# A change to a kernel

A Trainium2 kernel in Tile. Each change is traced through the code before it is run; then its result is given, and at the end why.

## The inputs

From the reference program:

~~~python
D_MODEL = 2048
BATCH = 1
SEQ = 256
DEPTH = 1
DEC_BATCH = 1
DEC_SEQ = 32
PAST_LEN = 256
CHUNK = 64
MIX_WIDTH = D_MODEL
GLA_WIDTH = MIX_WIDTH // 2
FOX_WIDTH = MIX_WIDTH - GLA_WIDTH
GLA_HEADS = 4
GLA_DV = GLA_WIDTH // GLA_HEADS
GLA_DK = GLA_DV // 2
GLA_RANK = 16
GLA_TAU = 16.0
FOX_HD = 128
FOX_HEADS = FOX_WIDTH // FOX_HD
FOX_QBLK = 128
D_FF = 4 * D_MODEL
EPS = 1e-6
PROJ_SIZES = (GLA_HEADS * GLA_DK, GLA_HEADS * GLA_DK, GLA_WIDTH, GLA_RANK, GLA_WIDTH,
              FOX_WIDTH, FOX_WIDTH, FOX_WIDTH, FOX_HEADS)
PROJ_WIDTH = 2 * GLA_HEADS * GLA_DK + 2 * GLA_WIDTH + GLA_RANK + 3 * FOX_WIDTH + FOX_HEADS
kernel_name = "hymba_gla_fox_stream_step"
_drawn_inputs = setup_inputs
def setup_inputs(seed: int = 0) -> dict:
    key = jax.random.key(seed)
    ks = jax.random.split(key, 20)
    def nrm(k, shape, scale=1.0):
        return jax.random.normal(k, shape, jnp.float32) * scale
    def gain(k, shape):
        return 1.0 + 0.05 * jax.random.normal(k, shape, jnp.float32)
    return {
        "x_prompt": nrm(ks[0], (BATCH, SEQ, D_MODEL)),
        "x_sample": nrm(ks[1], (DEC_BATCH, DEC_SEQ, D_MODEL)),
        "cache_fox_k": nrm(ks[2], (DEPTH, DEC_BATCH, PAST_LEN, FOX_HEADS, FOX_HD)),
        "cache_fox_v": nrm(ks[3], (DEPTH, DEC_BATCH, PAST_LEN, FOX_HEADS, FOX_HD)),
        "cache_fox_logf": jax.nn.log_sigmoid(nrm(ks[4], (DEPTH, DEC_BATCH, PAST_LEN, FOX_HEADS)) + 2.0),
        "state_gla": nrm(ks[5], (DEPTH, DEC_BATCH, GLA_HEADS, GLA_DK, GLA_DV), 0.5),
        "g_mix_pre": gain(ks[6], (DEPTH, D_MODEL)),
        "w_in": nrm(ks[7], (DEPTH, D_MODEL, PROJ_WIDTH), D_MODEL ** -0.5),
        "w_gla_gate_up": nrm(ks[8], (DEPTH, GLA_RANK, GLA_HEADS * GLA_DK), GLA_RANK ** -0.5),
        "b_gla_gate": nrm(ks[9], (DEPTH, GLA_HEADS * GLA_DK), 0.1),
        "b_fox_f": nrm(ks[10], (DEPTH, FOX_HEADS), 0.1),
        "g_gla_onorm": gain(ks[11], (DEPTH, GLA_WIDTH)),
        "w_out": nrm(ks[12], (DEPTH, MIX_WIDTH, D_MODEL), MIX_WIDTH ** -0.5),
        "g_mix_post": gain(ks[13], (DEPTH, D_MODEL)),
        "g_mlp_pre": gain(ks[14], (DEPTH, D_MODEL)),
        "w_mlp_up": nrm(ks[15], (DEPTH, D_MODEL, D_FF), D_MODEL ** -0.5),
        "w_mlp_down": nrm(ks[16], (DEPTH, D_FF, D_MODEL), D_FF ** -0.5),
        "g_mlp_post": gain(ks[17], (DEPTH, D_MODEL)),
    }
def setup_inputs(seed=0):
    import zlib
    import numpy as np
    out = dict(_drawn_inputs(seed))
    spreads = {}
    factors = {}
    for name, (base, spread) in spreads.items():
        noise = np.random.default_rng([zlib.crc32(name.encode()), seed]).standard_normal(out[name].shape)
        drawn = base * np.exp(spread * noise) if base else spread * noise
        out[name] = __import__('jax').numpy.asarray(drawn.astype(out[name].dtype))
    for name, factor in factors.items():
        out[name] = (out[name] * factor).astype(out[name].dtype)
    return out
~~~

## The kernel

This version passes the check below. Parts that the changes do not touch are left out, as marked.

~~~python
from collections import deque
from contextlib import ExitStack, nullcontext
import concourse.bass as bass
import concourse.tile as tile
from concourse import bass_utils, mybir
from concourse._compat import with_exitstack
F32 = mybir.dt.float32
F32R = mybir.dt.float32r
I32 = mybir.dt.int32
AF = mybir.ActivationFunctionType
ALU = mybir.AluOpType
AX = mybir.AxisListType
P = 128
D = 2048
KT = D // P
SEQ = 256
DEC = 32
PAST = 256
T = SEQ + DEC
CHUNK = 64
GH, DK, DV = 4, 128, 256
RANK = 16
TAU = 16.0
FH, HD = 8, 128
DFF = 4 * D
EPS = 1e-6
NEG = 1e30
C_QG, C_KG, C_VG, C_LR, C_RG, C_QF, C_KF, C_VF, C_FL = 0, 512, 1024, 2048, 2064, 3088, 4112, 5136, 6160
FL0 = 96
CW = 512
WARM = 8
KP = 2
NO = CW // P
NP = KT // KP
# ... lines 35 to 42 left out
):
    nc = tc.nc
    V, S, G, PE = nc.vector, nc.scalar, nc.gpsimd, nc.tensor
    const = ctx.enter_context(tc.tile_pool(name="const", bufs=1))
    actp = ctx.enter_context(tc.tile_pool(name="actp", bufs=1))
    resp = ctx.enter_context(tc.tile_pool(name="resp", bufs=1))
    wst = ctx.enter_context(tc.tile_pool(name="wst", bufs=4))
    wsp = ctx.enter_context(tc.tile_pool(name="wsp", bufs=4))
    dram = ctx.enter_context(tc.tile_pool(name="dram", bufs=1, space=bass.MemoryType.DRAM))
    ps = ctx.enter_context(tc.tile_pool(name="ps", bufs=4, space=bass.MemoryType.PSUM))
    with tc.high_priority():
        S.preload_act_table_set("natural_log_exp_and_others")
    def soon(offset=400):
        return tc.high_priority(offset=min(offset, tc.cur_priority))
    def accum():
        return ps.tile([P, 512], F32, name="acc", tag="acc", bufs=4)
    def aux():
        return ps.tile([P, 512], F32, name="aux", tag="aux", bufs=4)
    ones = const.tile([P, P], F32, name="ones")
    ones_r = const.tile([P, P], F32R, name="ones_r")
    eps_t = const.tile([P, 1], F32, name="eps_t")
    ident = const.tile([P, P], F32, name="ident")
# ... lines 65 to 71 left out
    vrow = const.tile([80, P], F32, name="vrow")
# ... lines 73 to 78 left out
    vec = const.tile([P, 80], F32, name="vec")
    def columns(a, b):
        pv = aux()
        PE.transpose(out=pv[:, a:b], in_=vrow[a:b, :], identity=ident[a:b, a:b])
        V.tensor_copy(out=vec[:, a:b], in_=pv[:, a:b])
    def vcol(nm, k):
        return vec[:, rows[nm] + k:rows[nm] + k + 1]
# ... lines 86 to 90 left out
    for g in range(2):
        z_order += [("qf", g, C_QF + g * CW), ("kf", g, C_KF + g * CW), ("vf", g, C_VF + g * CW)]
    z_order += [("rg", 0, C_RG), ("rg", 1, C_RG + CW)]
    for nm, i, c0 in z_order:
        chunks.append((Wi[:, c0:c0 + CW], high_first if (nm, i) == ("rg", 1) else low_first))
    nz = len(z_order)
    NC = D // CW
    for j in range(NC):
        chunks.append((w_out[0][:, j * CW:(j + 1) * CW], high_first))
    NB = DFF // D
    for b in range(NB):
        for j in range(NC):
            chunks.append((w_up[0][:, b * D + j * CW:b * D + (j + 1) * CW], low_first))
        for j in range(NC):
            chunks.append((w_down[0][b * D:(b + 1) * D, j * CW:(j + 1) * CW], low_first))
    staged, sent, ready = {}, {}, {}
    def stage(i):
        if i >= NP * len(chunks) or i in staged:
            return
        src, order = chunks[i // NP]
        k0 = order[i % NP] * KP
        st = wst.tile([P, KP, CW], F32, name="wstage", tag="wstage")
        n = 1 if i == 0 else KP
        with soon() if i >= NP else nullcontext():
            for a in range(0, KP, n):
                sent[i] = nc.sync.dma_start(out=st[:, a:a + n, :], in_=src[(k0 + a) * P:(k0 + a + n) * P, :]
                                            .rearrange("(k p) c -> p k c", p=P))
        staged[i] = st
    def split(i):
        if i >= NP * len(chunks) or i in ready:
            return
        stage(i)
        st = staged[i]
        hi = wsp.tile([P, KP, CW], F32R, name="whi", tag="whi")
        lo = wsp.tile([P, KP, CW], F32R, name="wlo", tag="wlo")
        with soon() if i >= NP else nullcontext():
            n = 1 if i == 0 else KP
            for a in range(0, KP, n):
                S.copy(out=hi[:, a:a + n, :], in_=st[:, a:a + n, :])
                V.tensor_tensor(out=lo[:, a:a + n, :], in0=st[:, a:a + n, :], in1=hi[:, a:a + n, :].bitcast(F32),
                                op=ALU.subtract)
        ready[i] = hi, lo
    background = deque()
    def tick(n=1):
        for _ in range(n):
            for _ in range(len(background)):
                g = background.popleft()
                r = next(g, None)
                if r is not None:
                    background.append(g)
                if r is not False:
                    break
    def drain():
        while background:
            tick()
    def gemm(ci, a_hi, a_lo, steps=1):
        accs = [accum() for _ in range(NO)]
        for p in range(NP):
# ... lines 149 to 154 left out
            for o in range(NO):
                sl = slice(o * P, (o + 1) * P)
                out = accs[o][:, 0:T]
                for kk in range(KP):
                    k = chunks[ci][1][p] * KP + kk
                    PE.matmul(out=out, lhsT=hi[:, kk, sl], rhs=a_hi[k], start=(p == 0 and kk == 0), stop=False)
                    PE.matmul(out=out, lhsT=hi[:, kk, sl], rhs=a_lo[k], start=False, stop=False)
                    PE.matmul(out=out, lhsT=lo[:, kk, sl], rhs=a_hi[k], start=False,
                              stop=(p == NP - 1 and kk == KP - 1))
            tick(steps)
        return accs
    def act_tiles():
        hi = [actp.tile([P, T], F32R, name=f"ah{k}", tag=f"ah{k}") for k in range(KT)]
        lo = [actp.tile([P, T], F32R, name=f"al{k}", tag=f"al{k}") for k in range(KT)]
        return hi, lo
    def rstd(tile_, ms, n, out):
        v, r, t = tile_(), tile_(), tile_()
        S.activation(out=r, in_=ms, func=AF.Ln, scale=1.0 / n, bias=eps_t)
        V.tensor_scalar(out=v, in0=ms, scalar1=1.0 / n, scalar2=EPS, op0=ALU.mult, op1=ALU.add)
        S.activation(out=r, in_=r, func=AF.Exp, scale=-0.5)
        V.scalar_tensor_tensor(out=t, in0=r, scalar=-0.5, in1=v, op0=ALU.mult, op1=ALU.mult)
        V.tensor_tensor(out=t, in0=t, in1=r, op=ALU.mult)
        V.scalar_tensor_tensor(out=out, in0=t, scalar=1.5, in1=r, op0=ALU.add, op1=ALU.mult)
    def tok_tile():
        return const.tile([P, 3], F32, name="tok", tag="tok", bufs=4)
    def broadcast_tokens(r, out):
        for t in range(3):
            n = P if t < 2 else DEC
            PE.matmul(out=out[:, t * P:t * P + n], lhsT=r[0:n, t:t + 1].broadcast_to([n, P]), rhs=ident[0:n, 0:n],
                      start=True, stop=True)
    def token_sums(pn, parts):
        for i, sq in enumerate(parts):
            last = i == len(parts) - 1
            with ExitStack() as high:
                if not last:
                    high.enter_context(soon())
                PE.matmul(out=pn[:, 0:1], lhsT=sq[:, 0:P], rhs=ones[:, 0:1], start=(i == 0), stop=False)
                for c in range(4):
                    PE.matmul(out=pn[32 * c:32 * c + DEC, 2:3], lhsT=sq[:, SEQ:T], rhs=ones[:, 0:1],
                              start=False, stop=False)
                PE.matmul(out=pn[:, 1:2], lhsT=sq[:, P:SEQ], rhs=ones[:, 0:1], start=False, stop=last)
    csc = dram.tile([FH, SEQ + PAST + DEC], F32, name="csc")
    xT = [resp.tile([P, T], F32, name=f"xT{k}", tag=f"r{k}") for k in range(KT)]
    rstd0 = const.tile([P, T], F32, name="rstd0")
    with ExitStack() as zc:
        zp = zc.enter_context(tc.tile_pool(name="zp", bufs=1))
        def t288():
            return zp.tile([P, T], F32, name="t288", tag="t288", bufs=13)
        def t384():
            return fox["pool"].tile([P, 384], F32, name="t384", tag="t384", bufs=4)
        h_hi, h_lo = act_tiles()
        xc = ExitStack()
        xin = xc.enter_context(tc.tile_pool(name="xin", bufs=1))
        xw = (256, 256, 512, 512, 512)
        xs = xin.tile([DEC, D], F32, name="xs")
        xn, xo, c0 = [], [], 0
        with tc.high_priority():
            S.dma_start(out=vrow[0:16, :], in_=vectors[0][2])
            for i, w in enumerate(xw):
                xi = xin.tile([P, 2, w], F32, name=f"xn{i}")
                nc.sync.dma_start(out=xi, in_=x_prompt[0][:, c0:c0 + w].rearrange("(t p) c -> p t c", p=P))
                if i < 2:
                    cs = slice(0, 512) if i == 0 else slice(512, D)
                    S.dma_start(out=xs[:, cs], in_=x_sample[0, :, cs])
                if i < 4:
                    stage(i)
                xn.append(xi)
                xo += [(i, c) for c in range(0, w, P)]
                c0 += w
        with tc.issue_after(ident_made.ins):
            for a, n, src in vectors[1:]:
                G.dma_start(out=vrow[a:a + n, :], in_=src)
        ssq = xin.tile([P, 3, len(xw)], F32, name="ssq")
        V.memset(ssq, 0.0)
        junk = xin.tile([P, 512], F32, name="junk", tag="junk")
        def add_input(q):
            for i in ((0, 1), (2,), (3,), (4,))[q]:
                for t in range(2):
                    S.activation(out=junk[:, 0:xw[i]], in_=xn[i][:, t, :], func=AF.Square,
                                 accum_out=ssq[:, t, i:i + 1])
            S.activation(out=junk[0:DEC, :], in_=xs[:, q * 512:(q + 1) * 512], func=AF.Square,
                         accum_out=ssq[0:DEC, 2, q:q + 1])
        def warm_up():
            w = aux()
            for _ in range(WARM):
                PE.matmul(out=w[:, 0:P], lhsT=ones, rhs=ones, start=True, stop=True)
        warm_up()
        columns(0, 16)
        for k in range(KT):
            px = aux()
            xi, c0 = xn[xo[k][0]], xo[k][1]
            for t in range(2):
                PE.transpose(out=px[:, t * P:(t + 1) * P], in_=xi[:, t, c0:c0 + P], identity=ident)
            PE.transpose(out=px[:, SEQ:T], in_=xs[:, k * P:(k + 1) * P], identity=ident[0:DEC, 0:DEC])
            g = vcol("pre", k)
            S.activation(out=h_hi[k], in_=px[:, 0:T], func=AF.Copy, scale=g)
            V.scalar_tensor_tensor(out=h_lo[k], in0=px[:, 0:T], scalar=g, in1=h_hi[k].bitcast(F32),
                                   op0=ALU.mult, op1=ALU.subtract)
            V.tensor_copy(out=xT[k], in_=px[:, 0:T])
            if k % KP == KP - 1:
                split(k // KP)
            if k % 4 == 3:
                add_input(k // 4)
        def input_norm():
            ms = tok_tile()
            V.tensor_reduce(out=ms, in_=ssq, axis=AX.X, op=ALU.add)
            r = tok_tile()
            rstd(tok_tile, ms, D, r)
            pb = aux()
            broadcast_tokens(r, pb)
            V.tensor_copy(out=rstd0, in_=pb[:, 0:T])
            columns(0, r0)
        def evac(acc, scale=1.0):
            z = zp.tile([P, T], F32, name="zt", tag="zt", bufs=22)
            with soon():
                V.scalar_tensor_tensor(out=z, in0=acc[:, 0:T], scalar=scale, in1=rstd0, op0=ALU.mult, op1=ALU.mult)
            return z
        z = {}
# ... lines 273 to 277 left out
        glp = glc.enter_context(tc.tile_pool(name="glp", bufs=1))
        def o_tile(k, name="oT"):
            return zp.tile([P, T], F32, name=f"{name}{k}", tag=f"oT{k}")
        oT = [o_tile(k) for k in range(8)]
        wsm = zp.tile([P, KT, RANK + FH], F32, name="wsm")
        bfx = zp.tile([P, 1], F32, name="bfx")
        clf = zp.tile([P, 2, FL0 + FH], F32, name="clf")
        G.memset(clf, 0.0)
        with nc.allow_non_contiguous_dma(reason="narrow columns"), tc.issue_after(sent[NP].ins):
            nc.sync.dma_start(out=wsm[:, :, 0:RANK], in_=Wi[:, C_LR:C_LR + RANK].rearrange("(k p) c -> p k c", p=P))
            nc.sync.dma_start(out=wsm[:, :, RANK:], in_=Wi[:, C_FL:C_FL + FH].rearrange("(k p) c -> p k c", p=P))
            nc.sync.dma_start(out=bfx[FL0:FL0 + FH, :], in_=b_fox.rearrange("o h -> h o"))
            nc.sync.dma_start(out=clf[:, :, FL0:], in_=cache_logf[0, 0].rearrange("(t p) h -> p t h", p=P))
        pick = zp.tile([P, P], F32, name="pick")
        G.memset(pick, 0.0)
        for at, c0, n in ((0, 0, RANK), (32, 0, RANK), (64, 0, RANK), (FL0, RANK, FH)):
            for q in range(4):
                G.tensor_tensor(out=pick[:, at:at + n], in0=pick[:, at:at + n],
                                in1=ident[:, 32 * q + c0:32 * q + c0 + n], op=ALU.add)
        wgu = glp.tile([P, GH * DK], F32, name="wgu")
        wgr = glp.tile([P, GH * DK], F32R, name="wgr")
        G.memset(wgr.bitcast(F32), 0.0)
        for q in (0, 32, 64):
            S.dma_start(out=wgu[q:q + RANK, :], in_=w_gate_up[0])
            S.copy(out=wgr[q:q + RANK, :], in_=wgu[q:q + RANK, :])
        V.tensor_tensor(out=wgr[32:32 + RANK, :], in0=wgu[32:32 + RANK, :], in1=wgr[32:32 + RANK, :].bitcast(F32),
                        op=ALU.subtract)
        am = glp.tile([P, P], F32, name="am")
        G.memset(am, 1.0)
        G.affine_select(out=am, in_=am, compare_op=ALU.is_ge, fill=0.0, base=0, pattern=[[1, P]],
                        channel_multiplier=-1)
        G.memset(am[0:CHUNK, CHUNK:P], 0.0)
        smask = glp.tile([P, T], F32, name="smask")
        G.memset(smask, 1.0)
        for n in range(5):
            G.memset(smask[:, n * CHUNK:n * CHUNK + 1], 0.0)
        att_t = [glp.tile([P, 2, P], F32, name=f"att{i}") for i in range(GH)]
        ats_t = [glp.tile([DEC, DEC], F32, name=f"ats{i}") for i in range(GH)]
        for i in range(GH):
            G.memset(att_t[i], 0.0)
            G.memset(ats_t[i], 0.0)
        zr = glp.tile([P, T], F32R, name="zr")
        G.memset(zr.bitcast(F32), 0.0)
        def log_sigmoid(out, in_, bias, n0, n1, w, pool_t):
            e, u, l = pool_t(), pool_t(), pool_t()
            sl = (slice(n0, n1), slice(0, w))
            S.activation(out=e[sl], in_=in_, func=AF.Abs, bias=bias)
            S.activation(out=e[sl], in_=e[sl], func=AF.Exp, scale=-1.0)
            V.tensor_scalar(out=u[sl], in0=e[sl], scalar1=1.0, scalar2=None, op0=ALU.add)
            S.activation(out=l[sl], in_=u[sl], func=AF.Ln)
            V.scalar_tensor_tensor(out=u[sl], in0=u[sl], scalar=-1.0, in1=e[sl], op0=ALU.add, op1=ALU.subtract)
            V.tensor_tensor(out=l[sl], in0=l[sl], in1=u[sl], op=ALU.subtract)
            V.tensor_scalar(out=u[sl], in0=in_, scalar1=bias, scalar2=0.0, op0=ALU.add, op1=ALU.min)
            V.tensor_tensor(out=out, in0=u[sl], in1=l[sl], op=ALU.subtract)
        FL = slice(FL0, FL0 + FH)
        lf = zp.tile([P, T], F32, name="lf")
        cc = zp.tile([P, SEQ + PAST + DEC], F32, name="cc")
        cq = zp.tile([P, 2, FH], F32, name="cq")
        cqs = zp.tile([P, 2], F32, name="cqs")
        cS = zp.tile([P, 2, PAST + DEC], F32, name="cS")
        def small_tile():
            wr = wsp.tile([P, KT, 32], F32, name="wr", tag="whi")
            G.memset(wr, 0.0)
            V.tensor_tensor(out=wr[:, :, 0:RANK + FH], in0=wsm,
                            in1=vec[:, 0:KT].unsqueeze(2).broadcast_to([P, KT, RANK + FH]), op=ALU.mult)
            acc = aux()
            for k in range(KT):
                q = 32 * (k % 4)
                PE.matmul(out=acc[q:q + 32, 0:T], lhsT=wr[:, k, :], rhs=xT[k], start=(k < 4), stop=(k >= KT - 4))
            zq = t288()
            V.tensor_tensor(out=zq, in0=acc[:, 0:T], in1=rstd0, op=ALU.mult)
            zs = aux()
            PE.matmul(out=zs[:, 0:T], lhsT=pick, rhs=zq, start=True, stop=True)
            for q in (0, 32):
                S.copy(out=zr[q:q + RANK, :], in_=zs[q:q + RANK, 0:T])
            rs = slice(64, 64 + RANK)
            S.copy(out=zr[rs, :], in_=zs[rs, 0:T])
            V.tensor_tensor(out=zr[rs, :], in0=zs[rs, 0:T], in1=zr[rs, :].bitcast(F32), op=ALU.subtract)
            log_sigmoid(lf[FL, :], zs[FL, 0:T], bfx[FL, :], FL0, FL0 + FH, T, t288)
            pl = aux()
            for t in range(3):
                n = P if t < 2 else DEC
                PE.transpose(out=pl[0:n, t * FH:(t + 1) * FH], in_=lf[FL, t * P:t * P + n],
                             identity=ident[FL, FL])
            ln = zp.tile([P, 3, FH], F32, name="ln")
# ... lines 363 to 374 left out
            V.tensor_tensor_scan(out=cc[FL, 0:SEQ], data0=on[FL, 0:SEQ], data1=lf[FL, 0:SEQ], initial=0.0,
                                 op0=ALU.mult, op1=ALU.add)
            V.tensor_tensor_scan(out=cc[FL, SEQ:SEQ + PAST], data0=on[FL, 0:PAST], data1=cl[FL, 0:PAST],
                                 initial=0.0, op0=ALU.mult, op1=ALU.add)
            V.tensor_tensor_scan(out=cc[FL, SEQ + PAST:], data0=on[FL, 0:DEC], data1=lf[FL, SEQ:T],
                                 initial=cc[FL, SEQ + PAST - 1:SEQ + PAST], op0=ALU.mult, op1=ALU.add)
            G.dma_start(out=csc, in_=cc[FL, :])
            pq = aux()
# ... lines 383 to 385 left out
            for g in range(2):
                for h in range(4):
                    hp = slice(32 * h, 32 * h + DEC)
                    row = csc[4 * g + h:4 * g + h + 1, :]
                    G.dma_start(out=cS[hp, g, :], in_=row[:, SEQ:].broadcast_to([DEC, PAST + DEC]))
                    with nc.allow_non_contiguous_dma(reason="a column"):
                        G.dma_start(out=cqs[hp, g:g + 1], in_=row[:, SEQ + PAST:].rearrange("o q -> q o"))
            for h in range(4):
                hp = slice(32 * h, 32 * h + DEC)
                G.affine_select(out=cS[hp, :, PAST:], in_=cS[hp, :, PAST:], compare_op=ALU.is_ge, fill=NEG, base=0,
                                pattern=[[0, 2], [-1, DEC]], channel_multiplier=1)
        def to_tokens(src, dst):
            pt = aux()
            for t in range(3):
                n = P if t < 2 else DEC
                PE.transpose(out=pt[0:n, t * P:(t + 1) * P], in_=src[:, t * P:t * P + n], identity=ident)
            S.copy(out=dst[:, 0:2, :], in_=pt[:, 0:2 * P].rearrange("p (t c) -> p t c", c=P))
            S.copy(out=dst[0:DEC, 2, :], in_=pt[0:DEC, 2 * P:3 * P])
        def gla_head(h):
            pg = aux()
            PE.matmul(out=pg[:, 0:T], lhsT=wgr[:, h * DK:(h + 1) * DK], rhs=zr, start=True, stop=True)
            qT, kT = z["qg", 0][h], z["kg", 0][h]
            b = t288()
            log_sigmoid(b, pg[:, 0:T], vcol("bg", h), 0, P, T, t288)
            V.tensor_tensor_scan(out=b, data0=smask, data1=b, initial=0.0, op0=ALU.mult, op1=ALU.add)
            e1, e2, e3 = t288(), o_tile(8 + h, "ki"), o_tile(12 + h, "ke")
            bl = b[:, 0:SEQ].rearrange("p (n c) -> p n c", c=CHUNK)
            G.tensor_tensor(out=e3[:, 0:SEQ].rearrange("p (n c) -> p n c", c=CHUNK),
                            in0=bl[:, :, CHUNK - 1:CHUNK].broadcast_to([P, 4, CHUNK]), in1=bl, op=ALU.subtract)
            G.tensor_tensor(out=e3[:, SEQ:T], in0=b[:, T - 1:T].broadcast_to([P, DEC]), in1=b[:, SEQ:T],
                            op=ALU.subtract)
            S.activation(out=e1, in_=b, func=AF.Exp, scale=1.0 / TAU)
            S.activation(out=e2, in_=b, func=AF.Exp, scale=-1.0 / TAU)
            S.activation(out=e3, in_=e3, func=AF.Exp, scale=1.0 / TAU)
            dec = glp.tile([P, 5], F32, name="dec", tag="dec", bufs=GH)
            G.tensor_copy(out=dec[:, 0:4], in_=e1[:, CHUNK - 1:SEQ:CHUNK])
            G.tensor_copy(out=dec[:, 4:5], in_=e1[:, T - 1:T])
            qi, ki, ke = t288(), e2, e3
            V.scalar_tensor_tensor(out=qi, in0=qT, scalar=DK ** -0.5, in1=e1, op0=ALU.mult, op1=ALU.mult)
            V.tensor_tensor(out=ki, in0=kT, in1=e2, op=ALU.mult)
            G.tensor_tensor(out=ke, in0=kT, in1=e3, op=ALU.mult)
            yield True
            pa = aux()
            for t in range(3):
                n = P if t < 2 else DEC
                sl = slice(t * P, t * P + n)
                PE.matmul(out=pa[0:n, sl], lhsT=ki[:, sl], rhs=qi[:, sl], start=True, stop=True)
            at, ats = att_t[h], ats_t[h]
            V.copy_predicated(out=at, mask=am.bitcast(I32).unsqueeze(1).broadcast_to([P, 2, P]),
                              data=pa[:, 0:SEQ].rearrange("p (t c) -> p t c", c=P))
            V.copy_predicated(out=ats, mask=am[0:DEC, 0:DEC].bitcast(I32), data=pa[0:DEC, SEQ:T])
            kN = glp.tile([P, 3, DK], F32, name="kNg", tag="kNg", bufs=GH)
            to_tokens(ke, kN)
            s_in = glp.tile([P, DV], F32, name="s_in", tag="s_in", bufs=GH)
            S.dma_start(out=s_in, in_=state_gla[0, 0, h])
            yield True
            while ("vg", h // 2) not in z:
                yield False
            vN = glp.tile([P, 3, DV], F32, name="vNg", tag="vNg", bufs=2)
            for j in range(2):
                to_tokens(z["vg", h // 2][2 * (h % 2) + j], vN[:, :, j * P:(j + 1) * P])
            yield True
            st = [None]
            for n in range(5):
                lo_ = (n % 2) * CHUNK
                rs, t = (slice(lo_, lo_ + CHUNK), n // 2) if n < 4 else (slice(0, DEC), 2)
                if n % 2 == 0:
                    pk = aux()
                c = slice(n % 2 * DV, n % 2 * DV + DV)
                PE.matmul(out=pk[:, c], lhsT=kN[rs, t, :], rhs=vN[rs, t, :], start=True, stop=True)
                s = glp.tile([P, DV], F32, name="gst", tag="gst", bufs=7)
                if n == 0:
                    V.tensor_copy(out=s, in_=pk[:, c])
                else:
                    V.scalar_tensor_tensor(out=s, in0=st[n] if n < 4 else s_in, scalar=dec[:, n:n + 1],
                                           in1=pk[:, c], op0=ALU.mult, op1=ALU.add)
                st.append(s)
            G.dma_start(out=st_p[0, 0, h], in_=st[4])
            G.dma_start(out=st_s[0, 0, h], in_=st[5])
            yield True
            sq = [t288(), t288()]
            for j in range(2):
                o = aux()
                vs = slice(j * P, (j + 1) * P)
                for t in range(2):
                    PE.matmul(out=o[:, t * P:(t + 1) * P], lhsT=vN[:, t, vs], rhs=at[:, t, :],
                              start=(t == 0), stop=False)
                PE.matmul(out=o[:, SEQ:T], lhsT=vN[0:DEC, 2, vs], rhs=ats, start=False, stop=False)
                for n in range(1, 4):
                    cs = slice(n * CHUNK, (n + 1) * CHUNK)
                    PE.matmul(out=o[:, cs], lhsT=st[n][:, vs], rhs=qi[:, cs], start=False, stop=False)
                PE.matmul(out=o[:, SEQ:T], lhsT=s_in[:, vs], rhs=qi[:, SEQ:T], start=False, stop=True)
                S.activation(out=sq[j], in_=o[:, 0:T], func=AF.Square)
                V.tensor_copy(out=oT[2 * h + j], in_=o[:, 0:T])
            G.tensor_tensor(out=sq[0], in0=sq[0], in1=sq[1], op=ALU.add)
            yield True
            pn = aux()
            hi, lo = (zp.tile([P, T], F32R, name="sqr", tag="t288", bufs=13) for _ in range(2))
            S.copy(out=hi, in_=sq[0])
            V.tensor_tensor(out=lo, in0=sq[0], in1=hi.bitcast(F32), op=ALU.subtract)
            PE.matmul(out=pn[:, 0:T], lhsT=ones_r, rhs=hi, start=True, stop=False)
            PE.matmul(out=pn[:, 0:T], lhsT=ones_r, rhs=lo, start=False, stop=True)
            r = t288()
            rstd(t288, pn[:, 0:T], DV, r)
            for j in range(2):
                k = 2 * h + j
                V.scalar_tensor_tensor(out=oT[k], in0=oT[k], scalar=vcol("on", k), in1=r,
                                       op0=ALU.mult, op1=ALU.mult)
            yield True
        fox = {}
        def fox_group(g):
            hs = slice(4 * g * HD, (4 * g + 4) * HD)
            kc = fox["pool"].tile([P, 2, 4 * HD], F32, name="kc", tag="kc")
            vc = fox["pool"].tile([P, 2, 4 * HD], F32, name="vc", tag="vc")
            S.dma_start(out=kc, in_=cache_k[0, 0].rearrange("(t p) h d -> p t (h d)", p=P)[:, :, hs])
            S.dma_start(out=vc, in_=cache_v[0, 0].rearrange("(t p) h d -> p t (h d)", p=P)[:, :, hs])
            cP = fox["pool"].tile([P, 4, SEQ], F32, name="cP", tag="cP")
            G.dma_start(out=cP, in_=csc[4 * g:4 * g + 4, 0:SEQ].unsqueeze(0).broadcast_to([P, 4, SEQ]))
            cD = fox["pool"].tile([P, 4, P], F32, name="cD", tag="cD")
            for o, i in ((cD, cP[:, :, 0:P]), (cP[:, :, P:SEQ], cP[:, :, P:SEQ])):
                G.affine_select(out=o, in_=i, compare_op=ALU.is_ge, fill=NEG, base=0, pattern=[[0, 4], [-1, P]],
                                channel_multiplier=1)
            kN = fox["pool"].tile([P, 3, 4 * HD], F32, name="kN", tag="kN")
            vN = fox["pool"].tile([P, 3, 4 * HD], F32, name="vN", tag="vN")
            fox.update(kc=kc, vc=vc, cP=cP, cD=cD, kN=kN, vN=vN, heads=0)
        def fox_head(g, j):
            h = 4 * g + j
            qT, kT = z["qf", g][j], z["kf", g][j]
            hs = slice(j * HD, (j + 1) * HD)
            kN, vN = fox["kN"][:, :, hs], fox["vN"][:, :, hs]
            cP, cD = fox["cP"], fox["cD"]
            pa = aux()
# ... lines 518 to 520 left out
            mx = zp.tile([P, 2], F32, name="mx", tag="mx", bufs=3)
            sm = zp.tile([P, 2], F32, name="sm", tag="sm", bufs=3)
            pT = t384()
            blocks = ((slice(0, P), cD), (slice(P, P + SEQ), cP))
            for i, (bs, ck) in enumerate(blocks):
                V.scalar_tensor_tensor(out=s[:, bs], in0=pa[:, bs], scalar=cq[:, i, h:h + 1], in1=ck[:, j, :],
                                       op0=ALU.add, op1=ALU.subtract)
                V.tensor_reduce(out=mx[:, i:i + 1], in_=s[:, bs], axis=AX.X, op=ALU.max, negate=True)
                S.activation(out=s[:, bs], in_=s[:, bs], func=AF.Exp, bias=mx[:, i:i + 1],
                             accum_out=sm[:, i:i + 1])
            V.reciprocal(out=sm, in_=sm)
            for i, (bs, _) in enumerate(blocks):
                G.tensor_scalar_mul(out=s[:, bs], in0=s[:, bs], scalar1=sm[:, i:i + 1])
            to_tokens(kT, kN)
            yield True
            pp = aux()
            for i in range(3):
                PE.transpose(out=pp[:, i * P:(i + 1) * P], in_=s[:, i * P:(i + 1) * P], identity=ident)
            V.tensor_copy(out=pT, in_=pp[:, 0:384])
            yield True
            while ("vf", g) not in z:
                yield False
            to_tokens(z["vf", g][j], vN)
            fox["heads"] += 1
            yield True
            po = aux()
            PE.matmul(out=po[:, 0:SEQ], lhsT=vN[:, 0, :], rhs=pT[:, 0:SEQ], start=True, stop=False)
            PE.matmul(out=po[:, P:SEQ], lhsT=vN[:, 1, :], rhs=pT[:, SEQ:384], start=False, stop=True)
            S.copy(out=oT[8 + h][:, 0:SEQ], in_=po[:, 0:SEQ])
            yield True
        def fox_sample(g):
            keys = []
            for j in range(4):
                hs = slice(j * HD, (j + 1) * HD)
                pk = aux()
                for t in range(2):
                    PE.transpose(out=pk[:, t * P:(t + 1) * P], in_=fox["kc"][:, t, hs], identity=ident)
                kcT = t288()
                S.copy(out=kcT[:, 0:PAST], in_=pk[:, 0:PAST])
                S.copy(out=kcT[:, PAST:T], in_=z["kf", g][j][:, SEQ:T])
                keys.append(kcT)
                yield True
            ps_ = aux()
            for j in range(4):
                PE.matmul(out=ps_[32 * j:32 * j + DEC, 0:T], lhsT=z["qf", g][j][:, SEQ:T], rhs=keys[j],
                          start=True, stop=True)
            s = t288()
            mx = zp.tile([P, 1], F32, name="mxs", tag="mxs", bufs=2)
            sm = zp.tile([P, 1], F32, name="sms", tag="sms", bufs=2)
            V.scalar_tensor_tensor(out=s, in0=ps_[:, 0:T], scalar=cqs[:, g:g + 1], in1=cS[:, g, :],
                                   op0=ALU.add, op1=ALU.subtract)
            V.tensor_reduce(out=mx, in_=s, axis=AX.X, op=ALU.max, negate=True)
            S.activation(out=s, in_=s, func=AF.Exp, bias=mx, accum_out=sm)
            V.reciprocal(out=sm, in_=sm)
            V.tensor_scalar_mul(out=s, in0=s, scalar1=sm)
            yield True
            pp = aux()
            for t in range(3):
                n = P if t < 2 else DEC
                PE.transpose(out=pp[0:n, t * P:(t + 1) * P], in_=s[:, t * P:t * P + n], identity=ident)
            pT = t384()
            V.tensor_copy(out=pT[:, 0:2 * P], in_=pp[:, 0:2 * P])
            V.tensor_copy(out=pT[0:DEC, 2 * P:384], in_=pp[0:DEC, 2 * P:384])
            yield True
            while fox["heads"] < 4:
                yield False
            po = aux()
            for j in range(4):
                hs = slice(j * HD, (j + 1) * HD)
                os_ = slice(DEC * j, DEC * j + DEC)
                for t in range(2):
                    PE.matmul(out=po[:, os_], lhsT=fox["vc"][:, t, hs], rhs=pT[:, t * P + 32 * j:t * P + 32 * j + DEC],
                              start=(t == 0), stop=False)
                PE.matmul(out=po[:, os_], lhsT=fox["vN"][0:DEC, 2, hs], rhs=pT[0:DEC, 2 * P + 32 * j:2 * P + 32 * j + DEC],
                          start=False, stop=True)
                S.copy(out=oT[8 + 4 * g + j][:, SEQ:T], in_=po[:, os_])
            hd = slice(4 * g, 4 * g + 4)
            for dst_p, dst_s, src in ((fk_p, fk_s, fox["kN"]), (fv_p, fv_s, fox["vN"])):
                for t in range(2):
                    G.dma_start(out=dst_p[0, 0, t * P:(t + 1) * P, hd, :],
                                in_=src[:, t, :].rearrange("p (h d) -> p h d", d=HD))
                G.dma_start(out=dst_s[0, 0, :, hd, :], in_=src[0:DEC, 2, :].rearrange("p (h d) -> p h d", d=HD))
            yield True
        def out_gate(k, acc):
            r = evac(acc)
            e = t288()
            S.activation(out=e, in_=r, func=AF.Exp, scale=-1.0)
            V.tensor_scalar(out=e, in0=e, scalar1=1.0, scalar2=None, op0=ALU.add)
            V.reciprocal(out=e, in_=e)
            G.tensor_tensor(out=r, in0=r, in1=oT[k], op=ALU.mult)
            V.tensor_tensor(out=oT[k], in0=r, in1=e, op=ALU.mult)
        rgs = []
        for ci in range(1, nz):
# ... lines 614 to 619 left out
            if nm == "rg" and i == 1:
                drain()
            accs = gemm(ci, h_hi, h_lo, 2 if ci >= nz - 2 else 1)
            if nm == "rg":
                rgs.append(accs)
                if i == 0:
                    for o in range(NO):
                        out_gate(o, accs[o])
                continue
            z[nm, i] = [evac(a, HD ** -0.5 if nm == "qf" else 1.0) for a in accs]
            if nm == "kg":
                small_tile()
                background.extend(gla_head(h) for h in range(GH))
            if nm == "kf" and i == 0:
                drain()
                glc.close()
                oT += [o_tile(k) for k in range(8, KT)]
                fox["pool"] = zc.enter_context(tc.tile_pool(name="fxp", bufs=1))
        o_hi, o_lo = act_tiles()
        def split_o(ks):
            for k in ks:
                S.copy(out=o_hi[k], in_=oT[k])
                V.tensor_tensor(out=o_lo[k], in0=oT[k], in1=o_hi[k].bitcast(F32), op=ALU.subtract)
        split_o(list(range(8, KT)) + list(range(NO)))
# ... lines 644 to 646 left out
    mp = ctx.enter_context(tc.tile_pool(name="mp", bufs=1))
    def tmp():
        return mp.tile([P, T], F32, name="tmp", tag="tmp", bufs=8)
    def add_square(total, src, first):
        if first:
            S.activation(out=total, in_=src, func=AF.Square)
        else:
            q = tmp()
            S.activation(out=q, in_=src, func=AF.Square)
            G.tensor_tensor(out=total, in0=total, in1=q, op=ALU.add)
    def square(src):
        q = tmp()
        S.activation(out=q, in_=src, func=AF.Square)
        return q
    xN = [mp.tile([P, w], F32, name=f"xN{t}", tag=f"n{t}") for t, w in enumerate((D, D, D // 4))]
    yN = [mp.tile([P, w], F32, name=f"yN{t}") for t, w in enumerate((D, D, D // 4))]
    for t in range(2):
        G.dma_start(out=xN[t], in_=x_prompt[0, t * P:(t + 1) * P, :])
    for c in range(4):
        G.dma_start(out=xN[2][32 * c:32 * c + DEC, :], in_=x_sample[0, :, c * 512:(c + 1) * 512])
    yT = [mp.tile([P, T], F32, name=f"yT{k}", tag=f"y{k}") for k in range(KT)]
    sac1 = mp.tile([P, T], F32, name="sac1", tag="sac", bufs=2)
    last = []
    for j in range(NC):
        accs = gemm(nz + j, o_hi, o_lo)
        for o in range(NO):
            k = NO * j + o
            acc = accs[o][:, 0:T]
            if j < NC - 1:
                add_square(sac1, acc, k == 0)
                S.activation(out=yT[k], in_=acc, func=AF.Copy, scale=vcol("post", k))
            else:
                q = square(acc)
                if o < NO - 2:
                    V.tensor_tensor(out=sac1, in0=sac1, in1=q, op=ALU.add)
                else:
                    last.append(q)
    pn = aux()
    token_sums(pn, [sac1] + last)
    for o in range(NO):
        k = KT - NO + o
        V.tensor_scalar_mul(out=yT[k], in0=accs[o][:, 0:T], scalar1=vcol("post", k))
# ... lines 689 to 692 left out
    def turn(c, t, py):
        for o in range(NO):
            PE.transpose(out=py[:, o * P:(o + 1) * P], in_=yT[NO * c + o][:, t * P:(t + 1) * P], identity=ident)
    early = [(c, t) for c in range(3) for t in range(2)]
    for i, (c, t) in enumerate(early):
        py = accum() if i < NO else aux()
        turn(c, t, py)
        S.copy(out=yN[t][:, c * CW:(c + 1) * CW], in_=py)
    m_hi, m_lo = act_tiles()
    sac2 = mp.tile([P, T], F32, name="sac2", tag="sac", bufs=2)
    order = {}
    def mlp_input(k):
        y = mp.tile([P, T], F32, name=f"y{k}", tag=f"uh{k}")
        with tc.issue_after(order[k - 1 if k < 4 else k - 3].ins) if k else nullcontext():
            V.tensor_tensor(out=y, in0=yT[k], in1=r1[:, 0:T], op=ALU.mult)
        if k < 3:
            order[k] = V.tensor_tensor(out=y, in0=y, in1=xT[k], op=ALU.add)
# ... lines 710 to 712 left out
        S.activation(out=m_hi[k], in_=y, func=AF.Copy, scale=g)
# ... lines 714 to 718 left out
    def mlp_inputs():
        for k in range(4, KT, 2):
            mlp_input(k)
            mlp_input(k + 1)
            yield True
# ... lines 724 to 726 left out
    r2 = mp.tile([P, T], F32, name="r2")
    def mlp_norm():
        pn = aux()
        PE.matmul(out=pn[:, 0:T], lhsT=ones, rhs=sac2, start=True, stop=True)
        rstd(tmp, pn[:, 0:T], D, r2)
# ... lines 732 to 743 left out
        py = aux()
# ... lines 745 to 749 left out
        V.scalar_tensor_tensor(out=yN[2], in0=py, scalar=rt1[:, 2:3], in1=xN[2], op0=ALU.mult, op1=ALU.add)
# ... lines 751 to 753 left out
    for b in range(NB):
        u_hi = [mp.tile([P, T], F32R, name=f"uh{k}", tag=f"uh{k}") for k in range(KT)]
        u_lo = [resp.tile([P, T], F32R, name=f"ul{k}", tag=f"r{k}") for k in range(KT)]
        for j in range(NC):
# ... lines 758 to 762 left out
            for o in range(NO):
                k = NO * j + o
                t = mp.tile([P, T], F32, name="ev", tag="ev", bufs=4)
# ... lines 766 to 775 left out
        if b == 0:
            dT = [mp.tile([P, T], F32, name=f"dT{k}", tag=f"y{k}") for k in range(KT)]
        if b == NB - 1:
            sac3 = mp.tile([P, T], F32, name="sac3", tag="sac", bufs=2)
            dN = [mp.tile([P, D], F32, name=f"dN{t}", tag=f"n{t}") for t in range(2)]
# ... lines 781 to 821 left out
    def finish(eng, t, src, c):
        r = rt3[:, t:t + 1]
        y = yN[t][:, c * CW:(c + 1) * CW]
        if eng is V:
            V.scalar_tensor_tensor(out=y, in0=src, scalar=r, in1=y, op0=ALU.mult, op1=ALU.add)
        else:
            S.activation(out=src, in_=src, func=AF.Copy, scale=r)
            G.tensor_tensor(out=y, in0=src, in1=y, op=ALU.add)
    def store(t, c, n):
        cs = slice(c * CW, (c + n) * CW)
        nc.sync.dma_start(out=y_prompt[0, t * P:(t + 1) * P, cs], in_=yN[t][:, cs])
    def dcol(t, c):
        return dN[t][:, c * CW:(c + 1) * CW]
# ... lines 835 to 847 left out
        S.dma_start(out=y_sample[0, :, c * CW:(c + 1) * CW], in_=yN[2][32 * c:32 * c + DEC, :])
# ... lines 849 to 851 left out
_INS = ["x_prompt", "x_sample", "cache_fox_k", "cache_fox_v", "cache_fox_logf", "state_gla", "g_mix_pre", "w_in",
        "w_gla_gate_up", "b_gla_gate", "b_fox_f", "g_gla_onorm", "w_out", "g_mix_post", "g_mlp_pre", "w_mlp_up",
        "w_mlp_down", "g_mlp_post"]
_OUTS = [(1, SEQ, D), (1, DEC, D), (1, 1, SEQ, FH, HD), (1, 1, SEQ, FH, HD), (1, 1, SEQ, FH), (1, 1, GH, DK, DV),
         (1, 1, DEC, FH, HD), (1, 1, DEC, FH, HD), (1, 1, DEC, FH), (1, 1, GH, DK, DV)]
def kernel(**inputs):
# ... lines 858 to 863 left out
    for name in _INS:
        a = _np.ascontiguousarray(inputs[name])
        arrays[f"in_{name}_dram"] = a
        args.append(nc.dram_tensor(f"in_{name}_dram", a.shape, mybir.dt.from_np(a.dtype), kind="ExternalInput").ap())
    for i, shape in enumerate(_OUTS):
        args.append(nc.dram_tensor(f"out_{i}_dram", shape, F32, kind="ExternalOutput").ap())
# ... lines 870 to 874 left out
~~~

## The check

Each version is built for the chip and then run in the instruction-level simulator with its race detector on. The run must end, and the outputs must be finite and agree with the reference within bounds. A version can fail by a data race, a semaphore race, a deadlock, NaN or inf, wrong values, a read of memory that it has not written, or a refusal by the build. The simulator fills memory that was never written with NaN and refuses most reads of bytes that still belong to an earlier tile. Tile gives a tile its slot at its first write; tiles of one tag take their slots in the order in which the code first writes them, while other ready work may be reordered; a deadlock over slots is found when the kernel is built. The race detector takes semaphore waits and drains, with what follows from them, as order. Queue order serves between TensorE's matmuls and transposes, except in the row-tile case below; on another engine it does not order a compute instruction's write after an earlier compute instruction's read, whatever the distance. It also counts as data races, when nothing orders them, two engines on one PSUM bank and 32-partition quadrant, reads included; two matmuls from different row tiles of one tiling mode into one bank and quadrant; and two Pool instructions in which different Q7 cores both read or both write the same 16 partitions, the cores being counted from each operand's start partition. A wait on an engine's compute instruction covers its earlier compute instructions. Most reads of SBUF or PSUM bytes last written under another tensor's name are refused, padding included.

## Change 1, to the kernel above

~~~diff
--- before.py
+++ after.py
@@ -311,7 +311,7 @@
         G.memset(smask, 1.0)
         for n in range(5):
             G.memset(smask[:, n * CHUNK:n * CHUNK + 1], 0.0)
-        att_t = [glp.tile([P, 2, P], F32, name=f"att{i}") for i in range(GH)]
+        att_t = [glp.tile([P, 3, P], F32, name=f"att{i}") for i in range(GH)]
         ats_t = [glp.tile([DEC, DEC], F32, name=f"ats{i}") for i in range(GH)]
         for i in range(GH):
             G.memset(att_t[i], 0.0)
@@ -424,6 +424,17 @@
             V.scalar_tensor_tensor(out=qi, in0=qT, scalar=DK ** -0.5, in1=e1, op0=ALU.mult, op1=ALU.mult)
             V.tensor_tensor(out=ki, in0=kT, in1=e2, op=ALU.mult)
             G.tensor_tensor(out=ke, in0=kT, in1=e3, op=ALU.mult)
+            c0, c1, c2, c3 = (slice(n * CHUNK, (n + 1) * CHUNK) for n in range(4))
+            kd = glp.tile([P, 2 * CHUNK], F32, name="kd", tag="kd", bufs=2)
+            kp, q3 = kd[:, 0:CHUNK], kd[:, CHUNK:]
+            V.tensor_scalar_mul(out=kp, in0=ke[:, c0], scalar1=dec[:, 1:2])
+            V.tensor_scalar_mul(out=q3, in0=qi[:, c3], scalar1=dec[:, 2:3])
+            kf = glp.tile([P, T], F32, name="kf", tag="kf", bufs=2)
+            G.tensor_tensor(out=dec[:, 2:3], in0=dec[:, 2:3], in1=dec[:, 3:4], op=ALU.mult)
+            G.tensor_scalar_mul(out=kf[:, c0], in0=kp, scalar1=dec[:, 2:3])
+            G.tensor_scalar_mul(out=kf[:, c1], in0=ke[:, c1], scalar1=dec[:, 2:3])
+            G.tensor_scalar_mul(out=kf[:, c2], in0=ke[:, c2], scalar1=dec[:, 3:4])
+            G.tensor_copy(out=kf[:, 3 * CHUNK:T], in_=ke[:, 3 * CHUNK:T])
             yield True
             pa = aux()
             for t in range(3):
@@ -431,11 +442,22 @@
                 sl = slice(t * P, t * P + n)
                 PE.matmul(out=pa[0:n, sl], lhsT=ki[:, sl], rhs=qi[:, sl], start=True, stop=True)
             at, ats = att_t[h], ats_t[h]
-            V.copy_predicated(out=at, mask=am.bitcast(I32).unsqueeze(1).broadcast_to([P, 2, P]),
+            V.copy_predicated(out=at[:, 0:3:2, :], mask=am.bitcast(I32).unsqueeze(1).broadcast_to([P, 2, P]),
                               data=pa[:, 0:SEQ].rearrange("p (t c) -> p t c", c=P))
             V.copy_predicated(out=ats, mask=am[0:DEC, 0:DEC].bitcast(I32), data=pa[0:DEC, SEQ:T])
+            yield True
+            px = aux()
+            lower, upper = slice(0, CHUNK), slice(CHUNK, P)
+            for rows_, cols, keys, queries in (
+                (lower, c0, kp, qi[:, c2]), (upper, c0, ke[:, c1], qi[:, c2]),
+                (lower, c1, kp, q3), (upper, c1, ke[:, c1], q3),
+                (lower, c2, ke[:, c0], qi[:, c1]), (lower, c3, ke[:, c2], qi[:, c3]),
+            ):
+                PE.matmul(out=px[rows_, cols], lhsT=keys, rhs=queries, start=True, stop=True)
+            S.copy(out=at[:, 1, :], in_=px[:, 0:P])
+            S.copy(out=at[lower, 0:3:2, upper], in_=px[lower, P:SEQ].rearrange("p (t c) -> p t c", c=CHUNK))
             kN = glp.tile([P, 3, DK], F32, name="kNg", tag="kNg", bufs=GH)
-            to_tokens(ke, kN)
+            to_tokens(kf, kN)
             s_in = glp.tile([P, DV], F32, name="s_in", tag="s_in", bufs=GH)
             S.dma_start(out=s_in, in_=state_gla[0, 0, h])
             yield True
@@ -445,35 +467,23 @@
             for j in range(2):
                 to_tokens(z["vg", h // 2][2 * (h % 2) + j], vN[:, :, j * P:(j + 1) * P])
             yield True
-            st = [None]
-            for n in range(5):
-                lo_ = (n % 2) * CHUNK
-                rs, t = (slice(lo_, lo_ + CHUNK), n // 2) if n < 4 else (slice(0, DEC), 2)
-                if n % 2 == 0:
-                    pk = aux()
-                c = slice(n % 2 * DV, n % 2 * DV + DV)
-                PE.matmul(out=pk[:, c], lhsT=kN[rs, t, :], rhs=vN[rs, t, :], start=True, stop=True)
-                s = glp.tile([P, DV], F32, name="gst", tag="gst", bufs=7)
-                if n == 0:
-                    V.tensor_copy(out=s, in_=pk[:, c])
-                else:
-                    V.scalar_tensor_tensor(out=s, in0=st[n] if n < 4 else s_in, scalar=dec[:, n:n + 1],
-                                           in1=pk[:, c], op0=ALU.mult, op1=ALU.add)
-                st.append(s)
-            G.dma_start(out=st_p[0, 0, h], in_=st[4])
-            G.dma_start(out=st_s[0, 0, h], in_=st[5])
+            pk = aux()
+            for t in range(2):
+                PE.matmul(out=pk[:, 0:DV], lhsT=kN[:, t, :], rhs=vN[:, t, :], start=(t == 0), stop=(t == 1))
+            PE.matmul(out=pk[:, DV:], lhsT=kN[0:DEC, 2, :], rhs=vN[0:DEC, 2, :], start=True, stop=True)
+            fin = [glp.tile([P, DV], F32, name="gst", tag="gst", bufs=3) for _ in range(2)]
+            S.copy(out=fin[0], in_=pk[:, 0:DV])
+            V.scalar_tensor_tensor(out=fin[1], in0=s_in, scalar=dec[:, 4:5], in1=pk[:, DV:], op0=ALU.mult, op1=ALU.add)
+            G.dma_start(out=st_p[0, 0, h], in_=fin[0])
+            G.dma_start(out=st_s[0, 0, h], in_=fin[1])
             yield True
             sq = [t288(), t288()]
             for j in range(2):
                 o = aux()
                 vs = slice(j * P, (j + 1) * P)
-                for t in range(2):
-                    PE.matmul(out=o[:, t * P:(t + 1) * P], lhsT=vN[:, t, vs], rhs=at[:, t, :],
-                              start=(t == 0), stop=False)
+                PE.matmul(out=o[:, 0:SEQ], lhsT=vN[:, 0, vs], rhs=at[:, 0:2, :], start=True, stop=False)
+                PE.matmul(out=o[:, P:SEQ], lhsT=vN[:, 1, vs], rhs=at[:, 2, :], start=False, stop=False)
                 PE.matmul(out=o[:, SEQ:T], lhsT=vN[0:DEC, 2, vs], rhs=ats, start=False, stop=False)
-                for n in range(1, 4):
-                    cs = slice(n * CHUNK, (n + 1) * CHUNK)
-                    PE.matmul(out=o[:, cs], lhsT=st[n][:, vs], rhs=qi[:, cs], start=False, stop=False)
                 PE.matmul(out=o[:, SEQ:T], lhsT=s_in[:, vs], rhs=qi[:, SEQ:T], start=False, stop=True)
                 S.activation(out=sq[j], in_=o[:, 0:T], func=AF.Square)
                 V.tensor_copy(out=oT[2 * h + j], in_=o[:, 0:T])
~~~

### Trace

**Step 1. Hunks, no judgement.**
- `att_t` grows from [P,2,P] to [P,3,P], in `glp`, four tiles, 512 bytes more each.
- Stage 1 of `gla_head` gains `kd` [P,128] (bufs=2), `kf` [P,T] (bufs=2), and an in-place update of `dec[:, 2:3]`.
- `copy_predicated` now writes `at[:, 0:3:2, :]`. A new `yield True` follows, then an aux tile `px` with six matmuls and two ScalarE copies. `to_tokens` now takes `kf`.
- The five-chunk state loop becomes three matmuls into one aux `pk`. `gst` goes from bufs=7 to bufs=3.
- The output product uses `at[:, 0:2, :]` and `at[:, 2, :]`, and the `st[n]` matmuls go.

**Step 2. Is the algebra the same?**
Let ke0..ke3 be the chunk keys decayed to their chunk's end. The old recurrence gives chunk 1 the state ke0; chunk 2 gets dec1·ke0 + ke1; chunk 3 gets dec2·(dec1·ke0 + ke1) + ke2. The new `kp` is ke0·dec1 and `q3` is qi3·dec2. `px` columns 0:64 hold kp·qi2 over ke1·qi2, columns 64:128 hold kp·q3 over ke1·q3, 128:192 hold ke0·qi1, and 192:256 hold ke2·qi3. Block `at[:, 1, :]` is keys 0..127 against queries 128..255, which matches. The final state needs ke0·dec1·dec2·dec3, ke1·dec2·dec3, ke2·dec3 and ke3. `kf` holds these once `dec[:, 2:3]` has been multiplied by `dec[:, 3:4]`. The values agree.

**Step 3. Is every byte written before it is read?**
`kf` is written at 0:64, 64:128, 128:192 and 192:288, so all 288 columns. `px[upper, 128:256]` is not written. The copies read `px[:, 0:P]` and `px[lower, P:SEQ]` only. `G.memset(att_t[i], 0.0)` covers the third block. `G.memset(am[0:CHUNK, CHUNK:P], 0.0)` keeps the predicated copy out of the block that the second ScalarE copy fills. Closed.

**Step 4. Do the PSUM groups hold?**
In `px` each matmul is its own group at column tile 0 or 64, M=64 and K=128, so all are one row tile. By the Trainium skill's PSUM page, a `first_mm` clears bits and leaves data, and none of these six accumulates, so they do not disturb each other. In `pk`, columns 0:256 finish both matmuls before the third starts at 256:512 with `start=True`; nothing accumulates onto 0:256 later. In `o`, the first matmul clears the bank and overwrites 0:256, the second adds at 128:256, then `ats` overwrites 256:288 and `s_in` adds there. Closed.

**Step 5. Engine legality and Pool hazards.**
The Pool operations on `kf` and `dec` have only SBUF operands, all starting at partition 0, so each Q7 core stays on its own partitions. VectorE reads `dec[:, 2:3]` for `q3` before Pool rewrites it; that tile dependency carries a semaphore from the framework. The final state on VectorE has one PSUM tensor input, `pk[:, DV:]`. The matmul rhs `at[:, 0:2, :]` carries 256 elements against 256 output columns. No fault is visible there.

**Step 6. Can `kd` and `kf`, two slots for four heads, block?**
`tick` rotates the heads, so kd0, kd1, kd2, kd3 are asked for before `px` of head 0 appears. kd2 waits for the matmuls of px0 that read kd0. Those need kd0, ke0, qi0 and an aux slot. The aux tiles before px0 are the `pg` and `pa` tiles; none of their evacuations reads kd2. So px0 can run, kd0 is released, and to_tokens(kf0) releases kf0. This loop over slots is open, not a cycle.

**Step 7. `gst` with three slots.**
Each `fin` tile is read only by its own store. The store waits on nothing of a later head, so slots come back. Closed.

**Step 8. What does the extra `yield True` do to the rotation?**
The head of `z_order` is partly left out. Heads are queued after "kg", and they need "vg",0 and "vg",1; the printed entries after the gap are the fox ones and "rg". Take kg, vg0, vg1, qf0. Each gemm ticks once for each of NP = 8 parts, as steps is 1 here.

Before: during vg0, the ticks are stage 1 of h0..h3 and `pa` of h0..h3. During vg1, h2 and h3 yield False, so h0 and h1 take vN, pk, output and norm: 4 × 2 = 8 ticks. Only then does vg1 enter `z`, and h2 and h3 fill vN after the output matmuls of h0 and h1.

After: during vg0, the same 8 ticks. During vg1: px of h0, h1, h2, h3 (4 ticks), vN of h0 and h1 (2), pk of h0 and h1 (2). The deque is then h2, h3, h0, h1. During qf0: vN of h2, vN of h3, then output of h0, output of h1.

**Step 9. Is vN now asked for too early?**
`vN = glp.tile([P, 3, DV], F32, name="vNg", tag="vNg", bufs=2)` has two slots, held by vN0 and vN1. Their last readers are the `lhsT=vN[...]` matmuls in the output stage, now later in code than the vN stages of h2 and h3. Each of those stages calls `to_tokens` twice, and each call takes `pt = aux()`, transposes into it, then runs `S.copy(out=dst[:, 0:2, :], in_=pt...)`.

The aux tag has bufs=4. Its first writes run in code order: pt2a, pt2b, pt3a, pt3b, then `o` of head 0. The transposes need only `z`, so four tiles take all four slots. pt2a and pt2b leave only after copies into vN2, which has no slot. pt3a and pt3b wait for vN3 likewise.

The cycle is: `o` of head 0 waits for an aux slot; an aux slot waits for the copy into vN2; vN2 waits for the release of vN0; vN0 waits for the matmuls into `o` of head 0. Reordering cannot put `o` ahead, because tiles of one tag are first written in code order.

**Step 10. Does the left-out part of `z_order` save it?**
If vg1 came sooner after kg, with vg0 already in `z`, the old rotation would itself fill vN for all four heads before any output stage and meet the same cycle. The passing version therefore supports the two-gemm spacing assumed. The left-out lines of `gemm` could hold extra ticks, but none is shown. With 8 per gemm, h0 and h1 need 2 × 5 ticks after `pa`, plus 2 for px of h2 and h3, to be done; output of both would need at least 10 before vg1 appears, against 8.

**Step 11. Weighing.**
Algebra, coverage, PSUM groups and engine rules hold. The slot cycle of step 9 follows from code order and fixed buffer counts, on every schedule, and is met at the build. The forecast is a deadlock over the `aux` and `vNg` slots, caused by the added yield shifting the stages.

Verdict before the run: it deadlocks (chance of passing: 9 in 100).

### Result

The version deadlocked.

~~~text
DeadlockException: Deadlock detected!
Tile vNg_1855 (needed by I-1860, InstTensorCopy from kernel.py::402) is waiting for a slot of tag 'vNg' (without tag= or offset=, a tile's tag is its name) of pool 'glp' (bufs=2); all of that tag's slots are held by vNg_1677, vNg_1720.
Tile aux_1943 (needed by I-1944, InstMatmult from kernel.py::484) is waiting for a slot of tag 'aux' (without tag= or offset=, a tile's tag is its name) of pool 'ps' (bufs=4); all of that tag's slots are held by aux_1856, aux_1862, aux_1899, aux_1905.
Tile zt_3886 (needed by I-3887, InstTensorScalarPtr from kernel.py::270) is waiting for a slot of tag 'zt' (without tag= or offset=, a tile's tag is its name) of pool 'zp' (bufs=22); all of that tag's slots are held by zt_2183, zt_2185, zt_2187, zt_2189, zt_2507, zt_2509, zt_2511, zt_2513, zt_2896, zt_2898, zt_2900, zt_2902, zt_3194, zt_3196, zt_3198, zt_3200, zt_3475, zt_3477, zt_3479, zt_3481, zt_3882, zt_3884.
Tile whi_3978 (needed by I-3980, InstTensorCopy from kernel.py::129) is waiting for a slot of tag 'whi' (without tag= or offset=, a tile's tag is its name) of pool 'wsp' (bufs=4); all of that tag's slots are held by whi_3814, whi_3849, whi_3896, whi_3936.
Tile acc_3892 (needed by I-3912, InstMatmult from kernel.py::160) is waiting for a slot of tag 'acc' (without tag= or offset=, a tile's tag is its name) of pool 'ps' (bufs=4); all of that tag's slots are held by acc_3530, acc_3531, acc_3890, acc_3891.
Tile wstage_4098 (needed by I-4099, InstDMACopy from kernel.py::116) is waiting for a slot of tag 'wstage' (without tag= or offset=, a tile's tag is its name) of pool 'wst' (bufs=4); all of that tag's slots are held by wstage_3934, wstage_3976, wstage_4018, wstage_4060.
If the tiles on a line above must be live at the same time, raise bufs= for their tag or give some of them another tag.
  line 880, in kernel: with _tile.TileContext(nc, schedule_with_timeline_sim=True) as tc:
~~~

## Trying a fix

Step 9 found it: `vNg_1855` waits behind `vNg_1677` and `vNg_1720`, while `aux_1943`, the first output tile, waits behind `aux_1856`, `aux_1862`, `aux_1899` and `aux_1905`. The `yield True` before `px = aux()` set it off; the old stage count must return.

~~~diff
--- before.py
+++ after.py
@@ -446,5 +446,4 @@
                               data=pa[:, 0:SEQ].rearrange("p (t c) -> p t c", c=P))
             V.copy_predicated(out=ats, mask=am[0:DEC, 0:DEC].bitcast(I32), data=pa[0:DEC, SEQ:T])
-            yield True
             px = aux()
             lower, upper = slice(0, CHUNK), slice(CHUNK, P)
~~~

Each head again has six stages, so the outputs of heads 0 and 1 precede the `vN` fills of heads 2 and 3, as in the passing kernel. `pa`, `px` and `pt` now share a stage but drain in order, none needing a later head; `kd` and `kf` slots return the same way. Remaining risk: `glp` grows by 2048 + 1024 + 2304 - 4096 = 1280 bytes per partition, and a race could have stayed hidden. Passing is likely. Chance of passing: 88 in 100.

The patched version passed the check.

The pass confirms that deleting the `yield True` is enough for the check; that `glp` still fits and that no race lay behind the deadlock are now shown too. The patched version was not run on a chip. The patch cures the fault. It gives up only the separate tick between `pa` and `px`, and keeps the new algebra whole. The sentence that the old stage count must return was too strong: raising `bufs=2` of `vNg` is another place to mend, untested.

## Why change 1 failed

The rule comes from the check's text: tiles of one tag are first written in the order in which the code writes them. A deadlock therefore arises where the tiles that hold all the slots of a tag can be released only after a later tile of that tag has been used; with a slot to spare, the later tile could still be written. Here the four `pt` tiles of heads 2 and 3 held all `aux` slots, and they could be released only after the `o` tiles had been used. Before the change, the outputs of heads 0 and 1 came first in that order, so both `vNg` slots had their last readers ahead of the fills for heads 2 and 3.

On a chip. The build stops while the instructions are being ordered, so no program exists and nothing reaches a chip.

The trace in hindsight. The forecast was right. Step 9 decided it, with the stage counts of step 8, and the message prints the same holders and waiters. The entries kg, vg0, vg1 of the left-out head of `z_order` and the left-out lines of `gemm` were assumed in steps 8 and 10; the printed holders agree with that spacing. The open doubt whether a hidden tick rescued the order is settled: it did not. The patched version, which differs by that one `yield True`, passed, so steps 2 to 5 on algebra, coverage, PSUM groups and engine rules hold for the check as well.

To carry over. When a `yield` is added to round-robin generators that share small slot tags, recount ticks per gemm and list which tiles are first written between a held tile's creation and its last reader. Here one extra stage put four aux tiles ahead of the matmuls that release vN.
